# A change to a kernel

A Trainium2 kernel in raw Bass. Each change is traced through the code before it is run; then its result is given, and at the end why.

## The inputs

From the reference program:

~~~python
D_MODEL = 1024
BATCH = 1
SEQ = 512
DEPTH = 1
MIX_WIDTH = D_MODEL
POOL_WIDTH = D_MODEL // 4
POOL_WINDOWS = (2, 4, 8, 16)
POOL_GROUP = POOL_WIDTH // len(POOL_WINDOWS)
HEAD_DIM = 64
ATTN_WIDTH = MIX_WIDTH - POOL_WIDTH
N_HEADS = ATTN_WIDTH // HEAD_DIM
DILATED_CONFIGS = ((128, 1), (512, 4), (2048, 16))
BLOCK = 128
ROPE_THETA = 10000.0
IN_WIDTH = POOL_WIDTH + 3 * ATTN_WIDTH
_FF_RAW = -(-8 * D_MODEL // 3)
D_FF = ((_FF_RAW + 255) // 256) * 256
EPS = 1e-6
CHUNK = 64
Q_BLOCK = 128
H_DIFF = 4
H_FOX = 6
H_CHUNK = 6
N_PREV_CHUNKS = 8
REL_CLIP = 128
D_FF_2 = 2816
CONV_WIDTH = 3
PLE_DIM = 256
NEG_INF = -1e30
W_DIFF = H_DIFF * HEAD_DIM
W_FOX = H_FOX * HEAD_DIM
W_CHUNK = H_CHUNK * HEAD_DIM
MIX_WIDTH_2 = W_DIFF + W_FOX + W_CHUNK
IN_SIZES = (W_DIFF,) * 5 + (W_FOX,) * 3 + (H_FOX,) + (W_CHUNK,) * 3
IN_COLS = sum(IN_SIZES)
IN_SPLITS = tuple(int(c) for c in np.cumsum(IN_SIZES)[:-1])
_drawn_inputs = setup_inputs
def setup_inputs(seed=0):
    out = dict(first_inputs(seed))
    for name, value in second_inputs(seed + 1).items():
        if name != "x":
            out[name + "_2"] = value
    return out
def setup_inputs(seed=0):
    import zlib
    import numpy as np
    out = dict(_drawn_inputs(seed))
    spreads = {}
    factors = {'qk_gain_2': 3.888,
     'lam_params_2': 8.0,
     'subln_gain_2': 5.3,
     'rel_bias_2': 8.0,
     'conv_b_2': 6.306,
     'ln_ple_2': 38.568,
     'ln_ffn_2': 3.699}
    for name, (base, spread) in spreads.items():
        noise = np.random.default_rng([zlib.crc32(name.encode()), seed]).standard_normal(out[name].shape)
        drawn = base * np.exp(spread * noise) if base else spread * noise
        out[name] = __import__('jax').numpy.asarray(drawn.astype(out[name].dtype))
    for name, factor in factors.items():
        out[name] = (out[name] * factor).astype(out[name].dtype)
    return out
~~~

## The kernel

This version passes the check below. Parts that the changes do not touch are left out, as marked.

~~~python
from contextlib import ExitStack
import numpy as np
import concourse.bass as bass
from concourse import mybir
P = 128
S = 512
T = S // P
D = 1024
KB = D // P
FF = 2816
MT = FF // P
HD = 64
EPS = 1e-6
ROOT = 1.0 / 32
CW = 256
# ... lines 16 to 19 left out
HALF = 256
# ... lines 21 to 33 left out
KH = KB // 2
# ... lines 35 to 112 left out
        for half in range(1 if chunk[0] == "pool" else 2):
# ... lines 114 to 223 left out
def two_blocks_kernel(nc, A, out):
# ... lines 225 to 227 left out
                             "combine", "out_rows"), 0)
    n1 = Counts(steps1, counted)
# ... lines 230 to 236 stand in the diff
    C_DOWN2 = C_UP2 + N_UP
    C_PP = C_DOWN2 + N_DOWN
    C_GATE = C_PP + 1
# ... lines 240 to 246 stand in the diff
    G_UP2 = G_OUT2 + T * N_OUT
    G_DOWN2 = G_UP2 + 2 * N_UP
    G_PP = G_DOWN2 + T * N_DOWN
# ... lines 250 to 298 left out
        m.bank, m.returned, given = {}, {}, []
# ... lines 300 to 326 left out
        earlier = [j for j, at_ in mx.ring_at.items() if at_ == mx.ring_at[k] - 2]
# ... lines 328 to 341 left out
    with ExitStack() as ctx:
        def sb(name, shape, dt=F32):
            return ctx.enter_context(nc.sbuf_tensor(name, shape, dt))
        def sem(name):
            return ctx.enter_context(nc.semaphore(name))
        x = sb("x", [P, T, D])
        h_hi = sb("h_hi", [P, KB, S], F32R)
        h_lo = sb("h_lo", [P, KB, S], F32R)
# ... lines 350 to 377 left out
        ps = ctx.enter_context(nc.psum_tensor("ps", [P, 8, 512], F32))
# ... lines 379 to 381 left out
        hid = at("hid", 0, [P, MT, S])
# ... lines 383 to 387 left out
        act_gate = at("act_gate", 80, [P, 2, S])
# ... lines 389 to 400 left out
        p1, p35, p5 = (at(name, kib, [P, 2, HALF]) for name, kib in (("p1", 88), ("p35", 90), ("p5", 92)))
        t_sums = [at(f"t_sum{i}", 20 + 4 * i, [P, KH, HALF]) for i in range(4)]
# ... lines 403 to 442 left out
        lo_done = sem("lo_done")
        products_done = sem("products_done")
# ... lines 445 to 456 left out
        h_lo_done = sem("h_lo_done")
# ... lines 458 to 496 left out
        gate_silu = sem("gate_silu")
# ... lines 498 to 500 left out
        hid_done = sem("hid_done")
# ... lines 502 to 508 left out
        raw_block = [sem("raw_block0"), sem("raw_block1")]
        w_sums = sem("w_sums")
        piece_hi = sem("piece_hi")
        piece_lo = sem("piece_lo")
        part_done = sem("part_done")
# ... lines 514 to 520 stand in the diff
        def by_cols(slot):
            return [w[:, slot, :].rearrange("p (k n) -> p k n", k=KB) for w in (w_raw, w_hi, w_lo)]
        def by_rows(slot):
            return [w[:, slot, :].rearrange("p (k n) -> p k n", k=RB) for w in (w_raw, w_hi, w_lo)]
        def gate_weights(slot):
            return [w[:, slot, :].rearrange("p (k n) -> p k n", k=KH) for w in (w_raw, w_hi, w_lo)]
        def gate_bank(c, t, at_, wide):
            return ps[:, 0 if c and at_ else 4 * c + t, at_:at_ + wide]
# ... lines 529 to 535 stand in the diff
        def piece(w, name, e):
            slot, n = PLACE[name] if name != "A22" else (LATE, 2 + e)
            return w[:, slot, QUARTER * n:QUARTER * n + QUARTER].rearrange("p (k n) -> p k n", n=P)
# ... lines 539 to 543 left out
        def tokens_of(h, half, tok):
            return h[:, KH * half:KH * half + KH, tok]
        def turned_sum(n):
            if n < 4:
                return t_hi[n - 1][:, :, :], t_lo[n - 1][:, :, :]
            return tokens_of(h_hi, 0, TOK2), tokens_of(h_lo, 0, TOK2)
        def acc(name, e):
# ... lines 551 to 556 stand in the diff
            with eng.Fori(1, N_BLOCK // 2 - 1) as i:
                for e in range(2):
# ... lines 559 to 593 left out
        def _(sp):
            def load(c, slot, src, rows=False, first=False):
                if not first:
                    sp.wait_ge(lo_done, 4 * (c - 1))
                dst = (by_rows if rows else by_cols)(slot)[0]
                sp.dma_start(dst, src).then_inc(raw_in[slot], 16)
            def cols(w, col):
                return w.rearrange("(k p) n -> p k n", p=P)[:, :, bass.ds(col, CW)]
            def rows(w):
                return w.rearrange("(j k p) n -> j p k n", p=P, k=RB)
            def row_chunks(w, c0, slots_free=((), ())):
                n = w.shape[0] // (RB * P)
                odd = n % 2
                for sem_, value in slots_free[0]:
                    sp.wait_ge(sem_, value)
                if odd:
                    load(c0, c0 % 2, rows(w)[0], rows=True)
                for sem_, value in slots_free[1]:
                    sp.wait_ge(sem_, value)
# ... lines 613 to 615 left out
            def out_chunks(w, c0, b):
                for j, c in enumerate(OUT_ORDER[b]):
                    load(c0 + j, (c0 + j) % 2, rows(w)[c], rows=True)
            def column_pairs(gate, up, off, c0):
                with sp.Fori(0, N_UP // 2) as i:
# ... lines 621 to 636 stand in the diff
                dst = projection_weights(mx, n)[0]
                if c >= 2:
                    sp.wait_ge(lo_done, 4 * (c - 1))
                at_ = 0
                for col, wide in columns(mx.chunks[k]):
                    sp.dma_start(dst[:, :, at_:at_ + wide], w[:, :, col:col + wide]).then_inc(raw_in[c % 2], 16)
                    at_ += wide
            def const(dst, src, **kw):
                sp.dma_start(dst, src, **kw).then_inc(const_in, 16)
            def bcast(a, n):
                return bass.AP(a.tensor, a.offset, [[0, P], [1, n]])
            for t in range(T):
                sp.dma_start(x[:, t, :], A["x"][0, P * t:P * t + P, :]).then_inc(x_in[t], 16)
# ... lines 650 to 688 left out
        def _(pool):
            chain = [0]
            def link(ins):
                chain[0] += 1
                ins.then_inc(pool_chain, 1)
                pool.wait_ge(pool_chain, chain[0])
# ... lines 695 to 730 left out
            def mixer(mx):
                for s in mx.steps:
# ... lines 733 to 773 left out
                    elif kind in ("widen", "mean", "pool_d"):
                        m = s[1]
                        u, d, spare = pool_u[:, m, :], pool_d[:, m, :], (pool_d[:, 1, :], pool_u[:, 0, :])[m]
                        if kind == "widen":
                            j = s[2]
                            dst, src = (spare, d)[j % 2], (u, spare, d, spare)[j]
# ... lines 780 to 787 left out
                        elif kind == "mean":
                            lo, win = HD * s[2], 2 << (2 * m + s[2])
                            src = (spare, d)[s[2]]
                            pool.wait_ge(normed, of["N"])
                            pool.wait_ge(lo_done, lo_split[0])
# ... lines 793 to 795 left out
                        else:
                            pool.tensor_tensor(d, d, u, ALU.subtract).then_inc(pool_out, 1)
            def first_weights():
                pool.wait_ge(lo_done, 2)
                for piece in (2, 3):
                    weights_lo(mixers[0], 0, piece)
            def block_sums(j, e, first=False):
# ... lines 803 to 806 left out
                pool.wait_ge(raw_block[e], raw_blocks(j, e))
# ... lines 808 to 820 left out
                pool.wait_ge(w_sums, 4 * j + 2)
                of_load(pool.tensor_tensor(s4, a12, s2, ALU.subtract))
# ... lines 823 to 835 stand in the diff
                link(pool.affine_select(out=nid[:, :], in_=nid[:, :].bitcast(F32), compare_op=ALU.not_equal, fill=-1.0,
                                        base=-row, pattern=[[-1, 6]], channel_multiplier=1))
            link(pool.memset(pool_w[:, :, :], 0.0))
# ... lines 839 to 843 left out
            pool.wait_ge(shared_filled, n1.n["shared"])
            gain(1, gain_post[:, :], "ln_post_mix")
# ... lines 846 to 852 stand in the diff
            gain(4, gain_pre[:, :], "ln_mix_2")
            with pool.Fori(1, N_BLOCK // 2) as i:
# ... lines 855 to 871 left out
            pool.wait_ge(products_done, G_OUT2 + T)
# ... lines 873 to 877 left out
            pool.wait_ge(h_lo_done, 4 * T)
# ... lines 879 to 881 left out
        def _(act):
            of_block = [0]
            def split_hi(c, slot, quarter, free):
                if quarter == 0:
                    act.wait_ge(raw_in[slot], raw_count(c) if isinstance(c, int) else
                                8 * c + (16 - 8 * slot + more_dmas(of_block[0], slot)))
                    if free is not None:
                        act.wait_ge(products_done, free)
                q = slice(QUARTER * quarter, QUARTER * quarter + QUARTER)
                act.activation(w_hi[:, slot, q], w_raw[:, slot, q], ACT.Copy).then_inc(hi_done, 1)
# ... lines 892 to 934 left out
            def mixer(mx):
                of_block[0] = mx.b
                for s in mx.steps:
# ... lines 938 to 948 left out
                    elif kind == "turn":
# ... lines 950 to 954 left out
                        for i in range(2):
                            rows = head_rows(i)[0]
                            act.activation(ring[rows, tiles[i], :], ps[rows, bank, :], ACT.Copy,
                                           scale=turn_scale(mx, g, rows)).then_inc(turn_hi_done, 1)
                        if j == 0:
                            act.wait_ge(turn_hi_done, 2 * (of["turn"] + 1))
                            for i in range(2):
                                rows, others = head_rows(i)
# ... lines 963 to 1016 left out
            def row_products(src, n, c0, g0, st0, ready, start=0, used=0, last_ready=()):
                def rows_hi(j, slot):
                    act.activation(st_hi[:, slot, :, :], source_rows(src, j), ACT.Copy).then_inc(st_hi_done, 1)
                def chunk(j, jslot):
                    for t in range(T):
                        slot = (c0 + jslot + 1) % 2
                        split_hi(c0 + j + 1, slot, t, g0 + T * j)
                        if t == 0:
                            for s, v in last_ready:
                                act.wait_ge(s, v)
                            rows_hi(j + 1, (jslot + 1) % 2)
                begun = max(start, 1)
                for t in range(T):
                    split_hi(c0 + begun, (c0 + begun) % 2, t, g0 + used)
                for s, v in ready:
                    act.wait_ge(s, v)
                rows_hi(begun, begun % 2)
                over_chunks(act, n, chunk, start=begun)
                chunk(n - 2, n - 2)
# ... lines 1036 to 1045 left out
            def first_rows_hi():
                act.activation(st_hi[:, 0, :, :], hid[:, 0:RB, :], ACT.Copy).then_inc(st_hi_done, 1)
            def block_swiglu():
                def hi(name, e):
                    act.activation(piece(w_hi, name, e), piece_source(name, e), ACT.Copy).then_inc(piece_hi, 1)
                def turned_hi(n):
                    act.activation(turned_sum(n)[0], t_sums[n - 1][:, :, :], ACT.Copy).then_inc(t_hi_done, 1)
# ... lines 1053 to 1064 stand in the diff
                    hi("A11", 0)
# ... lines 1066 to 1076 stand in the diff
                    hi("S1", 1)
                    act.wait_ge(part_done, 2)
                    copy(p1, "A", 0)
                    act.wait_ge(raw_block[1], 16)
# ... lines 1081 to 1088 stand in the diff
                    act.wait_ge(part_done, 4)
# ... lines 1090 to 1097 stand in the diff
                    hi("S2", 1 - e)
                    act.wait_ge(part_done, parts_done(p, 2))
                    copy(p5, "B", 1 - e)
# ... lines 1101 to 1107 left out
                    if last:
                        split_hi(C_DOWN1, C_DOWN1 % 2, 1, None)
                    else:
                        act.wait_ge(raw_block[e], raw_blocks(p + 2, e))
# ... lines 1112 to 1118 stand in the diff
                    act.wait_ge(part_done, parts_done(p, 5))
                    if last:
                        split_hi(C_DOWN1, C_DOWN1 % 2, 2, None)
                    else:
# ... lines 1123 to 1129 stand in the diff
                        split_hi(C_DOWN1, C_DOWN1 % 2, 3, None)
                    else:
                        act.wait_ge(w_sums, 4 * p + 11)
# ... lines 1133 to 1139 stand in the diff
                period(0, 0)
                period(1, 1)
# ... lines 1142 to 1144 left out
                act.wait_ge(part_done, parts_done(N_BLOCK - 1, 3))
            def conv_swiglu(c0, g0, hid0):
                def tap(dst, m, src, col, sem_):
                    act.activation(dst[:, m, :], src, ACT.Identity, bias=conv_cols[:, 3, bass.ds(col, 1)],
                                   scale=conv_cols[:, 2, bass.ds(col, 1)]).then_inc(sem_, 1)
                def pair(i, first=False, last=False):
                    if last:
                        first_rows_hi()
                    for q in range(0 if first else 4):
                        split_hi(2 * i + (c0 + 1), (c0 + 1) % 2, q, 4 * i + g0)
                    if first:
                        act.wait_ge(small_turned, 1)
                        act.activation(pT[:, :, :], ps[:, 4:6, :], ACT.Copy).then_inc(pT_done, 1)
                        act.wait_ge(conv_cols_done, 1)
                    for m in range(2):
                        act.wait_ge(products_done, 4 * i + (g0 + m + 1))
                        if not first:
                            act.wait_ge(hid_done, 2 * i + (hid0 + m - 1))
                        tap(act_gate, m, ps[:, m, :], 2 * i + m, gate_tap)
                    for q in range(4):
                        split_hi(2 * i + (c0 + 2), c0 % 2, q, 4 * i + (g0 + 2))
                    for m in range(2):
                        act.wait_ge(gate_conv, 2 * i + (m + 1))
                        act.activation(act_gate[:, m, :], act_gate[:, m, :], ACT.Silu).then_inc(gate_silu, 1)
                    for m in range(2):
                        act.wait_ge(products_done, 4 * i + (g0 + m + 3))
                        tap(act_val, m, ps[:, 2 + m, :], 2 * i + (MT + m), val_tap)
# ... lines 1172 to 1215 left out
        def _(dve):
            chain = [0]
            def link(ins):
                chain[0] += 1
                ins.then_inc(dve_chain, 1)
                dve.wait_ge(dve_chain, chain[0])
            def split_lo(c, slot, quarter):
                dve.wait_ge(hi_done, 4 * c + (quarter + 1))
                q = slice(QUARTER * quarter, QUARTER * quarter + QUARTER)
                dve.tensor_tensor(w_lo[:, slot, q], w_raw[:, slot, q], w_hi[:, slot, q].bitcast(F32), ALU.subtract).then_inc(lo_done, 1)
# ... lines 1226 to 1287 left out
            def rows_of_projection(mx, s):
# ... lines 1289 to 1312 left out
                else:
# ... lines 1314 to 1317 left out
                    ins = dve.tensor_tensor(heads_of(work[:, t, :]), heads_of(bank[:, 0:CW]),
# ... lines 1319 to 1325 left out
            def lower_parts(mx, s, of):
# ... lines 1327 to 1329 left out
                for i, tile in enumerate(tiles):
                    rows, others = head_rows(i)
                    dve.wait_ge(turn_hi_done, 2 * of["turn"] + i + 1)
                    low = ring[others, tile, :] if key else ring[rows, tile + 2, :]
                    ins = dve.scalar_tensor_tensor(out=low, in0=ps[rows, bank, :],
# ... lines 1335 to 1370 left out
                dve.tensor_tensor_reduce(out=prob[:, u % NPROB, 0:kn], in0=ps[:, mx.bank["S", m, t], 0:kn], in1=table, scale=-1.0,
                                         scalar=BIG, op0=ALU.add, op1=ALU.min, accum_out=neg_max[:, u % 8:u % 8 + 1])\
                    .then_inc(biased, 1)
            def mixer(mx):
                for s in mx.steps:
# ... lines 1376 to 1430 left out
                    elif kind == "mix":
# ... lines 1432 to 1434 left out
                        dve.scalar_tensor_tensor(out=first, in0=second, scalar=rden[:, u % 8:u % 8 + 1], in1=first,
                                                 op0=ALU.mult, op1=ALU.add).then_inc(mixed, 1)
# ... lines 1437 to 1449 left out
            def row_products(src, n, c0, g0, st0, start=0):
                def rows_lo(j, slot):
                    dve.wait_ge(st_hi_done, j + (st0 + 1))
                    dve.tensor_tensor(st_lo[:, slot, :, :], source_rows(src, j),
                                      st_hi[:, slot, :, :].bitcast(F32), ALU.subtract).then_inc(st_lo_done, 1)
                def chunk(j, jslot):
                    for t in range(T):
                        split_lo(c0 + j + 1, (c0 + jslot + 1) % 2, t)
                        if t == 0:
                            rows_lo(j + 1, (jslot + 1) % 2)
                begun = max(start, 1)
                for t in range(T):
                    split_lo(c0 + begun, (c0 + begun) % 2, t)
                rows_lo(begun, begun % 2)
                over_chunks(dve, n, chunk, start=begun)
                chunk(n - 2, n - 2)
# ... lines 1466 to 1469 left out
            def block_swiglu(st0):
                def lo(name, e, count):
                    dve.wait_ge(piece_hi, count)
                    dve.tensor_tensor(piece(w_lo, name, e), piece_source(name, e), piece(w_hi, name, e).bitcast(F32),
                                      ALU.subtract).then_inc(piece_lo, 1)
                def turned_lo(n):
# ... lines 1476 to 1522 stand in the diff
                    dve.tensor_tensor(sums_to(p, e, 0, TOK2), acc("A", e), p35[:, e, :], ALU.add).then_inc(sum_done, 1)
                    lo("S2", 1 - e, round_done(p + 2, 1))
                    if last:
                        split_lo(C_DOWN1, C_DOWN1 % 2, 0)
# ... lines 1527 to 1535 left out
                    lo("S3", 1 - e, round_done(p + 2, 2 if last else 4))
                    if low_turned:
                        turned_lo(low_turned)
# ... lines 1539 to 1545 stand in the diff
                        late_gated(p)
                    if last:
                        split_lo(C_DOWN1, C_DOWN1 % 2, 2)
                        split_lo(C_DOWN1, C_DOWN1 % 2, 3)
# ... lines 1550 to 1554 left out
                    if not last:
                        lo("A22", e, round_done(p + 2, 7))
                def second_rows(p, e):
                    dve.wait_ge(part_done, parts_done(p, 4))
# ... lines 1559 to 1576 stand in the diff
                period(1, 1)
                over_periods(dve, period)
                first_rows_lo(st0)
                period(N_BLOCK - 2, 0, last=True)
# ... lines 1581 to 1593 stand in the diff
                    dve.scalar_tensor_tensor(out=dst[:, m, 1:S], in0=src[:, 0:S - 1],
                                             scalar=conv_cols[:, 1, bass.ds(col, 1)], in1=dst[:, m, 1:S],
                                             op0=ALU.mult, op1=ALU.add).then_inc(tap_chain, 1)
                    dve.wait_ge(tap_chain, chain0)
                    return dve.scalar_tensor_tensor(out=dst[:, m, 2:S], in0=src[:, 0:S - 2],
                                                    scalar=conv_cols[:, 0, bass.ds(col, 1)], in1=dst[:, m, 2:S],
                                                    op0=ALU.mult, op1=ALU.add).then_inc(done, 1)
                def pair(i, first=False, last=False):
                    if last:
                        first_rows_lo(st0)
                    for q in range(0 if first else 4):
                        split_lo(2 * i + (c0 + 1), (c0 + 1) % 2, q)
                    if first:
                        dve.wait_ge(small_turned, 2)
                        dve.tensor_copy(conv_cols[:, :, :], ps[:, 6, 0:8 * MT].rearrange("p (j m) -> p j m", j=4))\
                            .then_inc(conv_cols_done, 1)
                        dve.wait_ge(conv_cols_done, 1)
                    for m in range(2):
                        taps(act_gate, m, ps[:, m, :], 2 * i + m, gate_tap, 2 * i + (m + 1), 6 * i + (m + 1), gate_conv)
                    for q in range(4):
                        split_lo(2 * i + (c0 + 2), c0 % 2, q)
                    for m in range(2):
                        taps(act_val, m, ps[:, 2 + m, :], 2 * i + (MT + m), val_tap, 2 * i + (m + 1),
                             6 * i + (2 * m + 3), tap_chain)
                        dve.wait_ge(tap_chain, 6 * i + (2 * m + 4))
                        dve.wait_ge(gate_silu, 2 * i + (MT + m + 1))
                        dve.tensor_tensor(hid[:, bass.ds(2 * i + m, 1), :].rearrange("p o n -> p (o n)"),
                                          act_gate[:, m, :], act_val[:, m, :], ALU.mult).then_inc(hid_done, 1)
# ... lines 1622 to 1625 left out
            def first_weights():
                dve.wait_ge(hi_done, 2)
                q = load_piece(mixers[0], 0, 0, 2)
                dve.tensor_tensor(w_lo[:, 0, q], w_raw[:, 0, q], w_hi[:, 0, q].bitcast(F32), ALU.subtract).then_inc(lo_done, 2)
# ... lines 1630 to 1653 left out
            for j in range(GATE_LOADS):
                for t in range(T):
                    if j + 1 < GATE_LOADS:
                        split_lo(C_GATE + j + 1, (C_GATE + j + 1) % 2, t)
                    for i, at_, wide, _ in gate_pieces(j, t):
                        gate, col = sig[:, i % 2, 0:wide], slice(512 * (j // 2) + at_, 512 * (j // 2) + at_ + wide)
# ... lines 1660 to 1664 left out
        def _(pe):
# ... lines 1666 to 1688 left out
            def turned_projection(bank, m, slot):
                _, hi, lo = by_cols(slot)
# ... lines 1691 to 1700 left out
            def first_product(mx, t, bank, hi, lo):
                tok = slice(P * t, P * t + P)
# ... lines 1703 to 1714 left out
            def mixer(mx):
                for s in mx.steps:
                    kind, of = s[0], mx.cnt.of[s]
                    if kind == "proj":
# ... lines 1719 to 1731 left out
                        _, hi, lo = projection_weights(mx, n)
                        tok, kb0, bank = slice(P * t, P * t + P), KH * half, ps[:, t, 0:width(mx.chunks[k])]
# ... lines 1734 to 1747 left out
                    elif kind == "poolproj":
# ... lines 1749 to 1754 left out
                        _, hi, lo = projection_weights(mx, n)
# ... lines 1756 to 1830 left out
                    elif kind == "PV":
                        m = s[1]
                        pair, hh = (m - 8 * mx.b) // 2, m % 2
# ... lines 1834 to 1855 left out
            def row_tile(t, rows_hi, rows_lo, slot, first, last):
                _, hi, lo = by_rows(slot)
                tok = slice(P * t, P * t + P)
# ... lines 1859 to 1869 left out
            def row_products(n, c0, st0, b, start=0, order=range(T), bank_waits={}, between={}):
                def chunk(j, jslot, first=False):
                    pe.wait_ge(lo_done, 4 * j + 4 * (c0 + 1))
                    pe.wait_ge(st_lo_done, j + (st0 + 1))
                    js = jslot % 2
                    for t in (order if first else range(T)):
                        if first:
                            if t in between:
                                between[t]()
                            for s, v in bank_waits.get(t, ()):
                                pe.wait_ge(s, v)
                        row_tile(t, st_hi[:, js], st_lo[:, js], (c0 + jslot) % 2, first, False)\
                            .then_inc(products_done, 1)
                if start == 0:
                    chunk(0, 0, first=True)
                over_chunks(pe, n, chunk, start=max(start, 1))
                for late, t in LAST_TILES:
                    j = n - 2 + late
                    if t == 0:
                        pe.wait_ge(lo_done, 4 * (c0 + j + 1))
                        pe.wait_ge(st_lo_done, j + (st0 + 1))
                    if late and t >= 2:
                        turn(b, t - 2)
                    row_tile(t, st_hi[:, j % 2], st_lo[:, j % 2], (c0 + j) % 2, False, late == 1).then_inc(products_done, 1)
            def up_products(c0, b, gate_read, gate0, hid0, small_turns=None):
                def of_half(which, m, half):
                    _, hi, lo = by_cols((c0 + which) % 2)
                    tok, col = slice(256 * half, 256 * half + 256), slice(P * m, P * m + P)
                    for q in range(4):
                        if m == 0 and half == 0:
                            pe.wait_ge(lo_done, 4 * (c0 + which) + q + 1)
# ... lines 1901 to 1904 left out
                def pair(i):
                    for which in range(2):
                        pe.wait_ge(lo_done, 8 * i + 4 * (c0 + which + 1))
                        for m in range(2):
                            if which == 0:
                                pe.wait_ge(gate_read, 2 * i + (gate0 + m - 1))
                            else:
                                pe.wait_ge(hid_done, 2 * i + (hid0 + m - 1))
                            turned_projection(2 * which + m, m, (c0 + which) % 2).then_inc(products_done, 1)
                pe.wait_ge(h_lo_done, T * b + 2)
# ... lines 1915 to 1920 left out
                pe.wait_ge(h_lo_done, T * b + T)
                if small_turns:
                    small_turns()
                for which in range(2):
# ... lines 1925 to 1930 stand in the diff
            def part(bank, name, e, rows_hi, rows_lo, first, count):
                pe.wait_ge(piece_lo, count)
                hi, lo = piece(w_hi, name, e), piece(w_lo, name, e)
                products(bank, [(hi[:, k, :], lo[:, k, :], rows_hi[:, k, :], rows_lo[:, k, :]) for k in range(KH)],
                         first=first, last=True).then_inc(part_done, 1)
            def of_tokens(half, tok):
                return tokens_of(h_hi, half, tok), tokens_of(h_lo, half, tok)
            def block_period(p, e, first=False):
                if first:
                    pe.wait_ge(t_lo_done, 2)
# ... lines 1941 to 1952 stand in the diff
                    pe.wait_ge(t_lo_done, 3)
                part(acc("A", e), "S3", e, *turned_sum(3), False, round_done(p + 1, 4))
                part(acc("C", 1 - e), "A12", 1 - e, *of_tokens(1, TOK1), True, round_done(p + 1, 5))
                pe.wait_ge(part_copied, copies_made(p + 1, 1))
                part(acc("B", 1 - e), "S4", 1 - e, *of_tokens(1, TOK2), False, round_done(p + 1, 6))
                pe.wait_ge(sum_done, sums_read(p, 2))
# ... lines 1959 to 1961 left out
            def block_products():
# ... lines 1963 to 1972 left out
                pe.wait_ge(part_copied, copies_made(N_BLOCK - 1, 2))
                part(acc("A", 1), "S2", 1, *turned_sum(2), False, round_done(N_BLOCK, 1))
            def last_p7():
                pe.wait_ge(sum_done, sums_read(N_BLOCK - 1, 1))
                part(acc("A", 1), "S3", 1, *turned_sum(3), False, round_done(N_BLOCK, 2))
            def last_p4():
                pe.wait_ge(sum_done, sums_read(N_BLOCK - 1, 2))
                part(acc("A", 1), "A22", 1, *turned_sum(4), False, round_done(N_BLOCK - 1, 7))
            def turn_small():
# ... lines 1982 to 1987 left out
                for j in range(4):
                    tr = pe.transpose(ps[:, 6, 2 * MT * j:2 * MT * j + 2 * MT], conv_rows[:, j, :],
                                      ident[0:2 * MT, 0:2 * MT])
                tr.then_inc(small_turned, 1)
            spread_first_gains()
            mixer(mixers[0])
            row_products(N_OUT, C_OUT1, 0, 1, start=2)
            up_products(C_UP1, 1, gate_silu, 0, 0)
            block_products()
            row_products(N_DOWN, C_DOWN1, N_OUT, 2, order=(3, 2, 1, 0), bank_waits={2: [(gate_silu, MT)], 0: [(hid_done, MT)]},
                         between={2: last_p7, 1: last_p4})
            mixer(mixers[1])
            row_products(N_OUT, C_OUT2, N_OUT + N_DOWN, 3, start=2)
            up_products(C_UP2, 3, gate_conv, 0, MT, turn_small)
            row_products(N_DOWN, C_DOWN2, 2 * N_OUT + N_DOWN, 4, order=(2, 3, 0, 1),
                         bank_waits={2: [(pT_done, 1)], 3: [(conv_cols_done, 1)],
                                     0: [(gate_conv, MT)], 1: [(hid_done, 2 * MT)]})
            pe.wait_ge(lo_done, 4 * (C_PP + 1))
            pe.wait_ge(st_lo_done, 2 * (N_OUT + N_DOWN) + 1)
            for t in range(T):
                turn_ahead(4, t)
                pe.wait_ge(h_lo_done, 4 * T + t + 1)
                row_tile(t, st_hi[:, 1], st_lo[:, 1], C_PP % 2, True, True).then_inc(products_done, 1)
            for j in range(GATE_LOADS):
                c, half = divmod(j, 2)
                _, hi, lo = gate_weights((C_GATE + j) % 2)
                for t in range(T):
                    if t == 0:
                        pe.wait_ge(lo_done, 4 * (C_GATE + j + 1))
                    if half == 0:
                        pe.wait_ge(pp_done, 2 * c + t // 2 + 1)
                    tok, pieces = slice(P * t, P * t + P), gate_pieces(2 * c + 1, t)
                    for i, at_, wide, _ in pieces:
# ... lines 2021 to 2026 left out
                        if half or i == pieces[-1][0]:
                            mm.then_inc(products_done, 1)
# ... lines 2029 to 2063 left out
    arrays, A = {}, {}
    for name, a in given.items():
        arrays[f"in_{name}_dram"] = a
        A[name] = nc.dram_tensor(f"in_{name}_dram", a.shape, mybir.dt.from_np(a.dtype), kind="ExternalInput").ap()
# ... lines 2068 to 2071 left out
~~~

## The check

Each version is built for the chip and then run in the instruction-level simulator with its race detector on. The run must end, and the outputs must be finite and agree with the reference within bounds. A version can fail by a data race, a semaphore race, a deadlock, NaN or inf, wrong values, a read of memory that it has not written, or a refusal by the build. The simulator fills memory that was never written with NaN and refuses most reads of bytes that still belong to an earlier tile. The race detector takes semaphore waits and drains, with what follows from them, as order. Queue order serves between TensorE's matmuls and transposes, except in the row-tile case below; on another engine it does not order a compute instruction's write after an earlier compute instruction's read, whatever the distance. It also counts as data races, when nothing orders them, two engines on one PSUM bank and 32-partition quadrant, reads included; two matmuls from different row tiles of one tiling mode into one bank and quadrant; and two Pool instructions in which different Q7 cores both read or both write the same 16 partitions, the cores being counted from each operand's start partition. A wait on an engine's compute instruction covers its earlier compute instructions. Most reads of SBUF or PSUM bytes last written under another tensor's name are refused, padding included.

## Change 1, to the kernel above

~~~diff
--- before.py
+++ after.py
@@ -230,7 +230,7 @@
     N_OUT, N_DOWN, N_UP = D // (RB * P), MT // RB, 2 * (MT // 2)
     C_OUT1 = 2 * PAIRS + 1
     C_UP1 = C_OUT1 + N_OUT
-    C_DOWN1 = C_UP1 + 2
+    C_DOWN1 = C_UP1 + 4
     C_MIX2 = C_DOWN1 + N_DOWN
     C_OUT2 = C_MIX2 + 2 * len(chunks2)
     C_UP2 = C_OUT2 + N_OUT
@@ -240,7 +240,7 @@
     C_END = C_GATE + GATE_LOADS
     G_OUT1 = n1.n["product"] - 2 * T
     G_UP1 = G_OUT1 + T * N_OUT
-    G_DOWN1 = G_UP1 + 4
+    G_DOWN1 = G_UP1 + 8
     G_MIX2 = G_DOWN1 + T * N_DOWN
     n2 = Counts(steps2, {**n1.n, "product": G_MIX2})
     G_OUT2 = n2.n["product"] - 2 * T
@@ -514,7 +514,6 @@
         sum_done = sem("sum_done")
         part_copied = sem("part_copied")
         t_sum = sem("t_sum")
-        t3_sum = sem("t3_sum")
         t_hi_done = sem("t_hi_done")
         t_lo_done = sem("t_lo_done")
         N_CONST, N_HEADS = 11, 4
@@ -529,7 +528,7 @@
         def gate_pieces(j, t):
             return [(i, at_, wide, G_GATE + T * j + t + (1 if at_ == 0 else 2))
                     for i, (c, t2, at_, wide) in enumerate(GATE_PIECES) if j == 2 * c + 1 and t == t2]
-        N_BLOCK = N_UP - 2
+        N_BLOCK = N_UP - 4
         EARLY, LATE = C_UP1 % 2, 1 - C_UP1 % 2
         PLACE = {"S1": (EARLY, 0), "A11": (EARLY, 1), "A12": (EARLY, 2), "S4": (EARLY, 3), "S2": (LATE, 0), "S3": (LATE, 1)}
         TOK1, TOK2 = slice(0, HALF), slice(HALF, S)
@@ -551,6 +550,13 @@
             return ps[:, {"A": 4, "B": 5, "C": 6}[name] - 4 * e, 0:HALF]
         def raw_blocks(j, e):
             return 8 * j + (16 - 8 * e)
+        gate_row = ps[:, 7, :]
+        late_gate = ps[:, 3, TOK2]
+        early_gate = act_gate[:, 1, TOK1]
+        def unsplit(half):
+            return ps[:, 4 + half:8:2, :].rearrange("p t (k n) -> p t k n", n=P)
+        def by_tiles(rows):
+            return rows.rearrange("p k (t n) -> p t k n", n=P)
         def hid_row(n, tok):
             return hid[:, bass.ds(n, 1), tok].rearrange("p o n -> p (o n)")
         def over_periods(eng, period):
@@ -621,16 +627,17 @@
                     load(2 * i + c0, c0 % 2, cols(gate, CW * i))
                     load(2 * i + (c0 + 1), (c0 + 1) % 2, cols(up, CW * i + off))
             def blocks(gate, up):
+                for i in range(2):
+                    for e, w in enumerate((gate, up)):
+                        load(C_UP1 + 2 * i + e, (C_UP1 + e) % 2, cols(w, CW * i))
                 for e, w in enumerate((gate, up)):
-                    load(C_UP1 + e, (C_UP1 + e) % 2, cols(w, 0))
-                for e, w in enumerate((gate, up)):
-                    sp.wait_ge(lo_done, 4 * (C_UP1 + e + 1))
-                    sp.dma_start(by_cols((C_UP1 + e) % 2)[0], cols(w, CW)).then_inc(raw_block[e], 16)
+                    sp.wait_ge(lo_done, 4 * (C_UP1 + e + 3))
+                    sp.dma_start(by_cols((C_UP1 + e) % 2)[0], cols(w, 2 * CW)).then_inc(raw_block[e], 16)
                 with sp.Fori(1, N_BLOCK // 2) as i:
                     for e, w in enumerate((gate, up)):
                         sp.wait_ge(piece_lo, round_done(2 * i + (e - 2)))
                         sp.wait_ge(w_sums, 8 * i + (4 * e - 4))
-                        sp.dma_start(by_cols((C_UP1 + e) % 2)[0], cols(w, CW * i + CW)).then_inc(raw_block[e], 16)
+                        sp.dma_start(by_cols((C_UP1 + e) % 2)[0], cols(w, CW * i + 2 * CW)).then_inc(raw_block[e], 16)
             def load_projection(mx, n):
                 c, (k, kb0, kbs) = mx.c0 + n, mx.loads[n]
                 w = A["w_in_2" if mx.b else "w_in"][0].rearrange("(k p) n -> p k n", p=P)[:, kb0:kb0 + kbs, :]
@@ -823,13 +830,6 @@
                 if not first or j:
                     pool.wait_ge(piece_lo, round_done(j, 4))
                 of_load(pool.tensor_tensor(s3, a11, a21, ALU.subtract))
-            def third_turned_sum():
-                pool.wait_ge(h_lo_done, 2 * T)
-                t3 = t_sums[2][:, :, :]
-                link(pool.tensor_tensor(t3, tokens_of(h_hi, 1, TOK2).bitcast(F32), tokens_of(h_hi, 0, TOK2).bitcast(F32),
-                                        ALU.subtract))
-                link(pool.tensor_tensor(t3, t3, tokens_of(h_lo, 1, TOK2).bitcast(F32), ALU.add))
-                pool.tensor_tensor(t3, t3, tokens_of(h_lo, 0, TOK2).bitcast(F32), ALU.subtract).then_inc(t3_sum, 1)
             norm(0, False, [first_weights])
             link(pool.memset(nid[:, :].bitcast(F32), 0.0))
             for row in (0, 32):
@@ -846,7 +846,6 @@
             gain(2, gain_pre[:, :], "ln_pre_ffn")
             norm(1, True)
             block_sums(0, 0, first=True)
-            third_turned_sum()
             block_sums(1, 1, first=True)
             pool.wait_ge(h_tok_done, 2 * T)
             gain(3, gain_post[:, :], "ln_post_ffn")
@@ -1053,12 +1052,23 @@
                 def copy(dst, name, e):
                     act.activation(dst[:, e, :], acc(name, e), ACT.Copy).then_inc(part_copied, 1)
                 def begin():
-                    act.wait_ge(products_done, G_UP1 + 1)
-                    act.activation(act_gate[:, 0, :], ps[:, 0, :], ACT.Silu).then_inc(gate_silu, 1)
+                    for m in range(2):
+                        act.wait_ge(products_done, G_UP1 + m + 1)
+                        act.activation(act_gate[:, m, :], ps[:, m, :], ACT.Silu).then_inc(gate_silu, 1)
+                    for q in range(4):
+                        split_hi(C_UP1 + 2, C_UP1 % 2, q, G_UP1 + 2)
                     act.wait_ge(t_sum, 1)
                     turned_hi(1)
-                    act.wait_ge(products_done, G_UP1 + 2)
-                    act.activation(act_gate[:, 1, :], ps[:, 1, :], ACT.Silu).then_inc(gate_silu, 1)
+                    for q in range(4):
+                        split_hi(C_UP1 + 3, (C_UP1 + 1) % 2, q, G_UP1 + 4)
+                    act.wait_ge(t_sum, 2)
+                    turned_hi(2)
+                    act.wait_ge(t_sum, 3)
+                    turned_hi(3)
+                    for m in range(2):
+                        act.wait_ge(products_done, G_UP1 + m + 5)
+                        act.wait_ge(hid_done, m + 1)
+                        act.activation(act_gate[:, m, :], ps[:, m, :], ACT.Silu).then_inc(gate_silu, 1)
                     act.wait_ge(w_sums, 1)
                     hi("S1", 0)
                     act.wait_ge(raw_block[0], 16)
@@ -1066,11 +1076,11 @@
                     hi("A12", 0)
                     act.wait_ge(w_sums, 3)
                     hi("S4", 0)
-                    act.wait_ge(t_sum, 2)
-                    turned_hi(2)
-                    act.wait_ge(products_done, G_UP1 + 4)
+                    act.wait_ge(products_done, G_UP1 + 8)
                     hi("A22", 0)
                     hi("S2", 0)
+                    act.wait_ge(t_sum, 4)
+                    turned_hi(4)
                     act.wait_ge(part_done, 1)
                     copy(p5, "B", 0)
                     act.wait_ge(w_sums, 5)
@@ -1081,8 +1091,6 @@
                     hi("A11", 1)
                     act.wait_ge(w_sums, 4)
                     hi("S3", 0)
-                    act.wait_ge(t3_sum, 1)
-                    turned_hi(3)
                     act.wait_ge(part_done, 3)
                     hi("A12", 1)
                     act.wait_ge(w_sums, 7)
@@ -1090,8 +1098,6 @@
                     copy(p35, "B", 0)
                     hi("S4", 1)
                     hi("A22", 1)
-                    act.wait_ge(t_sum, 3)
-                    turned_hi(4)
                 def period(p, e, last=False):
                     act.wait_ge(part_done, parts_done(p, 1))
                     act.wait_ge(w_sums, 4 * p + 6)
@@ -1112,7 +1118,7 @@
                         hi("A11", e)
                     if e == 0:
                         act.wait_ge(sum_done, sums_read(p, 1))
-                        act.activation(act_gate[:, 0, :], act_gate[:, 0, :], ACT.Silu).then_inc(gate_silu, 1)
+                        act.activation(gate_row, gate_row, ACT.Silu).then_inc(gate_silu, 1)
                     act.wait_ge(part_done, parts_done(p, 4))
                     act.wait_ge(w_sums, 4 * p + 8)
                     hi("S3", 1 - e)
@@ -1123,7 +1129,7 @@
                         hi("A12", e)
                     if e == 0:
                         act.wait_ge(sum_done, sums_read(p, 2))
-                        act.activation(act_gate[:, 1, TOK2], act_gate[:, 1, TOK2], ACT.Silu)
+                        act.activation(late_gate, late_gate, ACT.Silu)
                     act.wait_ge(part_done, parts_done(p, 6))
                     copy(p35, "B", 1 - e)
                     if last:
@@ -1133,7 +1139,7 @@
                         hi("S4", e)
                     act.wait_ge(part_done, parts_done(p, 7))
                     if e == 0:
-                        act.activation(act_gate[:, 1, TOK1], acc("A", e), ACT.Silu).then_inc(gate_silu, 1)
+                        act.activation(early_gate, acc("A", e), ACT.Silu).then_inc(gate_silu, 1)
                     if not last:
                         hi("A22", e)
                 begin()
@@ -1476,47 +1482,56 @@
                     hi, low = turned_sum(n)
                     dve.wait_ge(t_hi_done, n)
                     dve.tensor_tensor(low, t_sums[n - 1][:, :, :], hi.bitcast(F32), ALU.subtract).then_inc(t_lo_done, 1)
-                def difference(n, half, tok, other):
-                    dst = t_sums[n - 1][:, :, :]
-                    link(dve.tensor_tensor(dst, tokens_of(h_hi, half, tok).bitcast(F32), t_sums[other - 1][:, :, :],
-                                           ALU.subtract))
-                    dve.tensor_tensor(dst, dst, tokens_of(h_lo, half, tok).bitcast(F32), ALU.add).then_inc(t_sum, 1)
-                def first_pair(m):
-                    dve.wait_ge(gate_silu, m + 1)
-                    dve.wait_ge(products_done, G_UP1 + m + 3)
-                    dve.tensor_tensor(hid[:, m, :], act_gate[:, m, :], ps[:, 2 + m, :], ALU.mult).then_inc(hid_done, 1)
+                def token_sum(n):
+                    dst = by_tiles(t_sums[n - 1][:, :, :])
+                    if n == 2:
+                        dve.wait_ge(t_sum, 1)
+                        dve.tensor_tensor(dst, unsplit(1), by_tiles(t_sums[0][:, :, :]), ALU.subtract).then_inc(t_sum, 1)
+                        return
+                    if n == 4:
+                        dve.wait_ge(t_sum, 2)
+                        hi, lo = (tokens_of(h, 1, TOK1).bitcast(F32) for h in (h_hi, h_lo))
+                        link(dve.tensor_tensor(t_sums[3][:, :, :], hi, t_sums[1][:, :, :], ALU.subtract))
+                        dve.tensor_tensor(t_sums[3][:, :, :], t_sums[3][:, :, :], lo, ALU.add).then_inc(t_sum, 1)
+                        return
+                    hi, lo = (tokens_of(h, 0, (TOK1, TOK2)[n // 2]).bitcast(F32) for h in (h_hi, h_lo))
+                    link(dve.tensor_tensor(dst, unsplit(n // 2), by_tiles(hi), ALU.subtract))
+                    dve.tensor_tensor(t_sums[n - 1][:, :, :], t_sums[n - 1][:, :, :], lo, ALU.subtract).then_inc(t_sum, 1)
+                def first_pairs(i, m):
+                    dve.wait_ge(gate_silu, 2 * i + m + 1)
+                    dve.wait_ge(products_done, G_UP1 + 4 * i + m + 3)
+                    dve.tensor_tensor(hid[:, 2 * i + m, :], act_gate[:, m, :], ps[:, 2 + m, :], ALU.mult).then_inc(hid_done, 1)
                 def begin():
                     dve.wait_ge(h_lo_done, 2 * T)
-                    t1 = t_sums[0][:, :, :]
-                    link(dve.tensor_tensor(t1, tokens_of(h_hi, 0, TOK2).bitcast(F32), tokens_of(h_hi, 0, TOK1).bitcast(F32),
-                                           ALU.subtract))
-                    link(dve.tensor_tensor(t1, t1, tokens_of(h_lo, 0, TOK2).bitcast(F32), ALU.add))
-                    dve.tensor_tensor(t1, t1, tokens_of(h_lo, 0, TOK1).bitcast(F32), ALU.subtract).then_inc(t_sum, 1)
-                    dve.wait_ge(t_sum, 1)
-                    difference(2, 1, TOK2, 1)
-                    turned_lo(1)
+                    token_sum(1)
+                    for q in range(4):
+                        split_lo(C_UP1 + 2, C_UP1 % 2, q)
+                    token_sum(2)
+                    first_pairs(0, 0)
+                    first_pairs(0, 1)
+                    token_sum(3)
+                    for q in range(4):
+                        split_lo(C_UP1 + 3, (C_UP1 + 1) % 2, q)
+                    for n in range(3):
+                        turned_lo(n + 1)
+                    token_sum(4)
                     for n, name in enumerate(("S1", "A11", "A12", "S4")):
                         lo(name, 0, n + 1)
-                    turned_lo(2)
-                    first_pair(0)
+                    first_pairs(1, 0)
+                    first_pairs(1, 1)
                     lo("A22", 0, 5)
                     lo("S2", 0, 6)
-                    dve.wait_ge(t_sum, 2)
-                    difference(4, 1, TOK1, 2)
+                    lo("S1", 1, 7)
                     dve.wait_ge(part_done, 3)
                     dve.wait_ge(part_copied, copies_made(0, 2))
-                    dve.wait_ge(hid_done, 1)
-                    dve.tensor_tensor(act_gate[:, 0, TOK1], p1[:, 0, :], acc("C", 0), ALU.add).then_inc(sum_done, 1)
-                    first_pair(1)
-                    lo("S1", 1, 7)
+                    dve.tensor_tensor(gate_row[:, TOK1], p1[:, 0, :], acc("C", 0), ALU.add).then_inc(sum_done, 1)
                     lo("A11", 1, 8)
                     lo("S3", 0, 9)
-                    turned_lo(3)
                     lo("A12", 1, 10)
                     lo("S4", 1, 11)
                     lo("A22", 1, 12)
                 def sums_to(p, e, m, tok):
-                    return act_gate[:, m, tok] if e == 0 else hid_row(p + (m + 1), tok)
+                    return (late_gate if m else gate_row[:, tok]) if e == 0 else hid_row(p + (m + 3), tok)
                 def period(p, e, last=False, low_turned=None):
                     dve.wait_ge(part_done, parts_done(p, 1))
                     dve.wait_ge(part_copied, copies_made(p, 3))
@@ -1539,7 +1554,7 @@
                     dve.wait_ge(part_done, parts_done(p, 5))
                     dve.wait_ge(part_copied, copies_made(p + 1, 2))
                     if e:
-                        dve.wait_ge(hid_done, p + 2)
+                        dve.wait_ge(hid_done, p + 4)
                     dve.tensor_tensor(sums_to(p + 1, 1 - e, 0, TOK1), p1[:, 1 - e, :], acc("C", 1 - e), ALU.add)\
                         .then_inc(sum_done, 1)
                     if e:
@@ -1559,18 +1574,18 @@
                     dve.wait_ge(part_copied, copies_made(p, 1))
                     dve.tensor_tensor(sums_to(p, e, 1, TOK2), acc("A", e), p5[:, e, :], ALU.add).then_inc(sum_done, 1)
                 def gated(p):
-                    row = hid_row(p + 1, slice(0, S))
+                    row = hid_row(p + 3, slice(0, S))
                     dve.wait_ge(sum_done, sums_read(p, 1))
-                    dve.wait_ge(gate_silu, p + 2)
-                    dve.tensor_tensor(row, row, act_gate[:, 0, :], ALU.mult).then_inc(hid_done, 1)
+                    dve.wait_ge(gate_silu, p + 4)
+                    dve.tensor_tensor(row, row, gate_row, ALU.mult).then_inc(hid_done, 1)
                 def late_gated(p):
-                    row = hid_row(p + 2, TOK2)
+                    row = hid_row(p + 4, TOK2)
                     dve.wait_ge(sum_done, sums_read(p, 2))
-                    dve.wait_ge(gate_silu, p + 3)
-                    dve.tensor_tensor(row, row, act_gate[:, 1, TOK2], ALU.mult)
+                    dve.wait_ge(gate_silu, p + 5)
+                    dve.tensor_tensor(row, row, late_gate, ALU.mult)
                 def last_gated(p, e):
                     dve.wait_ge(part_done, parts_done(p, 7))
-                    dve.tensor_tensor(hid_row(p + 2, TOK1), acc("A", e), act_gate[:, 1, TOK1], ALU.mult)\
+                    dve.tensor_tensor(hid_row(p + 4, TOK1), acc("A", e), early_gate, ALU.mult)\
                         .then_inc(hid_done, 1)
                 begin()
                 period(0, 0, low_turned=4)
@@ -1581,13 +1596,13 @@
                 p = N_BLOCK - 1
                 dve.wait_ge(part_done, parts_done(p, 1))
                 dve.wait_ge(part_copied, copies_made(p, 3))
-                dve.tensor_tensor(hid_row(p + 1, TOK2), acc("A", 1), p35[:, 1, :], ALU.add).then_inc(sum_done, 1)
+                dve.tensor_tensor(hid_row(p + 3, TOK2), acc("A", 1), p35[:, 1, :], ALU.add).then_inc(sum_done, 1)
                 gated(p)
                 dve.wait_ge(part_done, parts_done(p, 2))
-                dve.tensor_tensor(hid_row(p + 2, TOK2), acc("A", 1), p5[:, 1, :], ALU.add).then_inc(sum_done, 1)
+                dve.tensor_tensor(hid_row(p + 4, TOK2), acc("A", 1), p5[:, 1, :], ALU.add).then_inc(sum_done, 1)
                 late_gated(p)
                 dve.wait_ge(part_done, parts_done(p, 3))
-                dve.tensor_tensor(hid_row(p + 2, TOK1), acc("A", 1), act_gate[:, 1, TOK1], ALU.mult).then_inc(hid_done, 1)
+                dve.tensor_tensor(hid_row(p + 4, TOK1), acc("A", 1), early_gate, ALU.mult).then_inc(hid_done, 1)
             def conv_swiglu(c0, g0, st0):
                 def taps(dst, m, src, col, ready, count, chain0, done):
                     dve.wait_ge(ready, count)
@@ -1925,6 +1940,7 @@
                     for m in range(2):
                         of_half(which, m, 1).then_inc(products_done, 1)
                 if b == 1:
+                    pair(1)
                     return
                 with pe.Fori(1, N_UP // 2) as i:
                     pair(i)
@@ -1941,12 +1957,12 @@
                 pe.wait_ge(part_copied, copies_made(p, 2))
                 part(acc("A", e), "S2", e, *turned_sum(2), False, round_done(p + 1, 1))
                 if first:
-                    pe.wait_ge(gate_silu, 2)
+                    pe.wait_ge(gate_silu, 4)
                 part(acc("B", 1 - e), "S1", 1 - e, *turned_sum(1), True, round_done(p + 1, 2))
                 if e == 0:
-                    pe.wait_ge(hid_done, p + 2)
+                    pe.wait_ge(hid_done, p + 4)
                 else:
-                    pe.wait_ge(gate_silu, p + 3)
+                    pe.wait_ge(gate_silu, p + 5)
                 part(acc("A", 1 - e), "A11", 1 - e, *of_tokens(0, TOK1), True, round_done(p + 1, 3))
                 pe.wait_ge(sum_done, sums_read(p, 1))
                 if first:
~~~

### Trace

1. The diff, in order.
- `C_DOWN1` becomes C_UP1+4, `G_DOWN1` becomes G_UP1+8: the counts of weight chunks and of plain up products.
- `t3_sum` is removed; `N_BLOCK` becomes N_UP-4 = 18.
- New views: `gate_row` = PSUM bank 7, `late_gate` = bank 3 TOK2, `early_gate` = `act_gate[:, 1, TOK1]`, `unsplit` = banks 4,6 or 5,7, and `by_tiles`.
- SP: two plain pairs are loaded, and blocks start at column 2*CW.
- Pool: `third_turned_sum` and its call go.
- ACT `begin`: two plain pairs, all the turned sums; the Silus move to bank 7 and bank 3.
- DVE `begin`: `token_sum`, `first_pairs`, row indices +2, gates read from PSUM.
- PE: `pair(1)` for b == 1, and wait values +2 (`gate_silu`, `hid_done`).

2. Counts. MT = 22, N_UP = 22, N_BLOCK = 18. `hid_done`: 4 from `first_pairs`, then 18 from the blocks, 22 = MT. `gate_silu`: 4 in `begin`, then 2 for each of 9 even periods, 22 = MT. Both totals meet the `bank_waits` of the down product. C_DOWN1 and C_UP1 keep their relative parity. The last weight block sits at column 256*8+512 = 2560, and 2560+256 = 2816. These close.

3. Do the second pair's loads and splits deadlock? The load of C_UP1+2 needs `lo_done` 4*(C_UP1+1), the split of chunk C_UP1. ACT then splits it after products G_UP1+2, and C_UP1+3 after G_UP1+4. PE `pair(1)` waits for `lo_done` 4*(C_UP1+3), `gate_silu` 1 and 2, then `lo_done` 4*(C_UP1+4), `hid_done` 1 and 2. DVE gives `hid_done` 1 and 2 from the first products, before `token_sum(3)`. ACT's second Silus wait for products G_UP1+5 and +6 and `hid_done` 1 and 2, which also protects `act_gate`. No cycle here.

4. Turned sums. `token_sum(1)` = second tokens minus first tokens of half 0 (hi, then lo). Sum 2 = half 1 TOK2 minus sum 1. Sum 3 = half 1 minus half 0 of TOK2. Sum 4 = half 1 TOK1 hi minus sum 2, plus lo. These are the old formulas, provided banks 4 to 7 hold turned tiles 2 and 3, half by half; the `turn` lines are left out. Each PSUM-reading instruction has one PSUM input, so the Trainium skill's PSUM limit of one tensor input for VectorE is kept.

5. Can sum 4 overwrite something still needed? `turned_sum(4)` lies in `h_hi`/`h_lo` half 0, TOK2. `turned_hi(4)` follows ACT's wait for `products_done` G_UP1+8, so every plain product has read them, and `t_sum` 4, which covers `token_sum(3)`. Closed.

6. Does PE overwrite banks 4 to 7 while DVE reads them in `token_sum`? The first parts wait for `piece_lo` counts, and `lo("S1", 0, 1)` comes after all three `turned_lo`, hence after sums 1 to 3. DVE's own first write of bank 7, `gate_row[:, TOK1]`, comes after the waits in `turned_lo(3)` on `t_hi_done` 3, which ACT gives after `t_sum` 3. Closed.

7. Are banks 3 and 7 free while the blocks run? `acc` uses 4, 5, 6 for e = 0 and 0, 1, 2 for e = 1. Bank 3 is last read by `first_pairs(1, 1)`. In the middle, p = 7: `gated(7)` reads `gate_row` and gives `hid_done` 11; the next sum into `gate_row` waits for `hid_done` p+4 = 11. The Silu of `gate_row` waits for `sum_done`, and `gated` for `gate_silu` p+4. The steady state closes.

8. The end: who next writes banks 7 and 3? `row_products(N_DOWN, C_DOWN1, ..., order=(3, 2, 1, 0), bank_waits={2: [(gate_silu, MT)], 0: [(hid_done, MT)]}, between={2: last_p7, 1: last_p4})`. A row tile is 128 tokens by D = 1024 columns of fp32, which is two banks, and four tiles take all eight. The later call ties tile 2 to `pT_done` (banks 4, 5), tile 3 to `conv_cols_done` (bank 6), tile 0 to `gate_conv` (banks 0, 1) and tile 1 to `hid_done` (banks 2, 3). So tile t has banks 2t and 2t+1: tile 3 has 6 and 7, and tile 1 has 2 and 3. The body of `row_tile` is partly left out, but these waits and the size agree.

9. What does PE wait for before tile 3? In `chunk(0, 0, first=True)`: `lo_done` 4*(C_DOWN1+1) and `st_lo_done` st0+1. For t = 3 neither `between` nor `bank_waits` has an entry. DVE issues `first_rows_lo(st0)` before `period(16, 0, last=True)`, and `split_lo(C_DOWN1, ..., 3)` within that period. Both therefore precede DVE's closing lines for p = 17.

10. The closing lines for p = 17: wait for `parts_done(p, 1)`, write `hid_row(20, TOK2)`, then `gated(17)`, which reads `gate_row`, that is bank 7. PE's last part before the down product is `part(acc("A", 1), "S2", 1, ..., round_done(N_BLOCK, 1))`, after which it goes on to tile 3. `last_p7`, with its wait for `sum_done`, comes only between tile 3 and tile 2. Does any PE wait before tile 3 cover `gated(17)`? That would need `hid_done` 21 or something later from DVE. The only printed waits in the first chunk reaching so far are `sum_done` sums_read(17, 2) in `last_p4` and `hid_done` MT before tile 0, both after tile 3. The omitted lines of `block_products` cannot contain them ahead of the S2 part either, since `gated(17)` itself follows DVE's wait for the last block's parts.

11. Hence tile 3's matmuls into bank 7, with `first` set, and DVE's read of `gate_row` are unordered. The old gate lived in SBUF `act_gate[:, 0, :]`, so tile 3 was free to run early. The Trainium skill's PSUM page states that a TensorE write and a VectorE read on one bank and quadrant at once are a collision, and that nothing in hardware arbitrates; all four quadrants are shared here.

12. Bank 3 likewise: `last_p4` waits for `sum_done` sums_read(17, 2), given by the sum into `hid_row(21, TOK2)`. `late_gated(17)` then reads `late_gate` after that sum. Tile 1 writes bank 3 right after `last_p4`, and nothing waits for that read. A second race of the same kind.

13. Weighing. The start-up and the periods close, and no cycle was found. The first fault met is tile 3 of the down product overwriting bank 7 with no order against the last `gated`; bank 3 under tile 1 follows. Overwritten gate values would also be wrong, but the race detector reports the unordered accesses first. The forecast is a data race on PSUM between TensorE and VectorE at the change from blocks to down product.

Verdict before the run: it fails with a data race (chance of passing: 4 in 100).

### Result

The version failed with a data race.

~~~text
PsumBankConflict: PSUM bank conflict (core 0): DVE READ(ps) and the earlier PE WRITE(ps) both use PSUM bank 7, partitions 0-31, and nothing orders them: the earlier instruction is PE instruction #3032 and engine DVE is only synchronized with PE instructions through #3020.
Prior Instruction I-8726 :  PE Matmult out=[dt.float32@ps_set+3584:[[4096, 128], [1, 512]]] in=[dt.float32r@w_hi_set+3584:[[4096, 128], [1, 512]], dt.float32r@st_lo_51_set+896:[[2048, 128], [1, 128]]] start_tensor_calc=False stop_tensor_calc=False tile_size=(128, 128) tile_position=(0, 0)  update:S[products_done]++1
Current Instruction I-4649 : DVE TensorTensor wait:S[gate_silu]>=21 out=[dt.float32@hid_49_set+10240:[[11264, 128], [1, 512]]] in=[dt.float32@hid_49_set+10240:[[11264, 128], [1, 512]], dt.float32@ps_set+3584:[[4096, 128], [1, 512]]] op=AluOpType.mult  update:S[hid_done]++1
~~~

## Trying a fix

Steps 9 to 11 found it: I-8726 is tile 3 writing bank 7, I-4649 is `gated(17)` behind `gate_silu` 21. Tile 3 must wait for `hid_done` MT - 1. Step 12's bank 3 slip needs `hid_done` MT before tile 1, since `late_gated` increments nothing.

~~~diff
--- before.py
+++ after.py
@@ -2011,5 +2011,6 @@
             up_products(C_UP1, 1, gate_silu, 0, 0)
             block_products()
-            row_products(N_DOWN, C_DOWN1, N_OUT, 2, order=(3, 2, 1, 0), bank_waits={2: [(gate_silu, MT)], 0: [(hid_done, MT)]},
+            row_products(N_DOWN, C_DOWN1, N_OUT, 2, order=(3, 2, 1, 0),
+                         bank_waits={3: [(hid_done, MT - 1)], 2: [(gate_silu, MT)], 1: [(hid_done, MT)]},
                          between={2: last_p7, 1: last_p4})
             mixer(mixers[1])
~~~

`gated(17)` gives `hid_done` 21 without needing `last_p7` or `last_p4`, so tile 3 can wait for it. `last_p4` is issued before tile 1's wait and lets DVE's last product give 22, which covers `late_gated(17)` and, by the tile order, tile 0. These dependencies form no cycle. The Silus come before the gated products through `gate_silu`. The main risk is a later fault, in a left-out line, that the stopped run hid. Chance of passing: 86 in 100.

The patched version passed the check.

The pass bears out both waits together; neither was run alone, no message reported bank 3, and the patched version was not run on a chip. The fault is cured, with more order than needed at tile 1: "needs `hid_done` MT" is too strong, since an increment on the last `late_gated` would do. Tile 1's overlap with the last product, which reads bank 0 and SBUF, is given up.

## Why change 1 failed

The deciding rule is in the stated check: two engines on one PSUM bank and quadrant need an order, reads included. Before the change the gate lay in SBUF `act_gate`, so the down product's tiles could not touch it. The PSUM page of the Trainium skill says such an overlap raises `PSUM_COLLISION` and mostly corrupts the read. An early tile 3 would also replace the gate, so results on a chip could be wrong (not run).

The trace in hindsight. The forecast was right, and steps 8 to 11 decided it. Step 8 rested on an omitted `row_tile` body, inferred from sizes and the later call's waits; the message confirms bank 7 for tile 3. Step 10 argued past the omitted lines of `block_products` by dependence, and that argument holds. Step 4's assumption about turned tiles in banks 4 to 7 and step 3's freedom from deadlock are supported by the patched version, which keeps those lines and passes. Step 12's second race, on bank 3, was not reported; the patched version orders that read through the last product's `hid_done`.

To carry over. When an operand moves from SBUF into a PSUM bank, find every access of another engine to that bank and its quadrants, in the neighbouring phases too, and check that waits or drains order it against the operand's writes and reads. Here the missing order was between the last read and the next phase's matmul; a wait on a later compute instruction of the reading engine covers the read too.
